# A change to a kernel

A Trainium2 kernel in raw Bass. Each change is traced through the code before it is run; then its result is given, and at the end why.

## The inputs

From the reference program:

~~~python
D_MODEL = 1024
BATCH = 1
SEQ = 128
DEPTH = 2
DEC_BATCH = 1
DEC_SEQ = 512
PAST_LEN = 128
GRID_W = 64
EPS = 1e-6
CONV_W = 512
CONV_K = 3
GLA_HEADS = 4
GLA_DK = 128
GLA_DV = 128
GLA_QK_W = GLA_HEADS * GLA_DK
GLA_W = GLA_HEADS * GLA_DV
GLA_RANK = 16
GLA_TAU = 16.0
GLA_CHUNK = 64
ATT_HEADS = 8
ATT_KV_HEADS = 2
ATT_GROUP = ATT_HEADS // ATT_KV_HEADS
HEAD_DIM = 64
ATT_W = ATT_HEADS * HEAD_DIM
KV_W = ATT_KV_HEADS * HEAD_DIM
WINDOW = 128
BLOCK = 128
ROPE_THETA = 10000.0
N_BRANCH = 3
BRANCH_W = 512
N_EXPERT_GROUPS = 4
EXPERTS_PER_GROUP = 4
N_EXPERTS = N_EXPERT_GROUPS * EXPERTS_PER_GROUP
TOP_K = 2
D_EXPERT = 256
SPLITS = (CONV_W, CONV_W, CONV_W, GLA_QK_W, GLA_QK_W, GLA_W, GLA_W, GLA_RANK, GLA_RANK, ATT_W, KV_W, KV_W, D_MODEL, D_MODEL, D_MODEL)
N_IN = sum(SPLITS)
NEG_INF = -1e30
kernel_name = "hybrid_diffusion_prefix_step"
_drawn_inputs = setup_inputs
def setup_inputs(seed: int = 0) -> dict:
    key = jax.random.key(seed)
    ks = jax.random.split(key, 27)
    D = D_MODEL
    def nrm(i, shape, scale):
        return jax.random.normal(ks[i], shape, jnp.float32) * scale
    return {
        "x_prompt": nrm(0, (BATCH, SEQ, D), 1.0),
        "x_sample": nrm(1, (DEC_BATCH, DEC_SEQ, D), 1.0),
        "state_gla": nrm(2, (DEC_BATCH, DEPTH, 2, GLA_HEADS, GLA_DK, GLA_DV), 0.5),
        "cache_k": nrm(3, (DEC_BATCH, DEPTH, PAST_LEN, ATT_KV_HEADS, HEAD_DIM), 1.0),
        "cache_v": nrm(4, (DEC_BATCH, DEPTH, PAST_LEN, ATT_KV_HEADS, HEAD_DIM), 1.0),
        "c": nrm(5, (DEC_BATCH, D), 1.0),
        "c_ctx": nrm(6, (D,), 1.0),
        "w_ada": nrm(7, (DEPTH, D, 6 * D), 0.5 * D ** -0.5),
        "b_ada": nrm(8, (DEPTH, 6 * D), 0.02),
        "norm1_g": 1.0 + nrm(9, (DEPTH, D), 0.02),
        "norm2_g": 1.0 + nrm(10, (DEPTH, D), 0.02),
        "w_in": nrm(11, (DEPTH, D, N_IN), D ** -0.5),
        "conv_w": nrm(12, (DEPTH, CONV_K, CONV_W), CONV_K ** -0.5),
        "gla_w_gate": nrm(13, (DEPTH, 2, GLA_RANK, GLA_QK_W), GLA_RANK ** -0.5),
        "gla_b_gate": 1.0 + nrm(14, (DEPTH, 2, GLA_QK_W), 0.5),
        "gla_norm_g": 1.0 + nrm(15, (DEPTH, GLA_W), 0.02),
        "attn_sink": nrm(16, (DEPTH, ATT_HEADS), 0.5),
        "w_branch": nrm(17, (DEPTH, N_BRANCH, BRANCH_W, D), BRANCH_W ** -0.5),
        "w_out": nrm(18, (DEPTH, D, D), D ** -0.5),
        "w_route_group": nrm(19, (DEPTH, D, N_EXPERT_GROUPS), D ** -0.5),
        "b_route_group": nrm(20, (DEPTH, N_EXPERT_GROUPS), 0.01),
        "w_route_expert": nrm(21, (DEPTH, D, N_EXPERTS), D ** -0.5),
        "b_route_expert": nrm(22, (DEPTH, N_EXPERTS), 0.01),
        "w_exp_gate": nrm(23, (DEPTH, N_EXPERTS, D, D_EXPERT), D ** -0.5),
        "w_exp_up": nrm(24, (DEPTH, N_EXPERTS, D, D_EXPERT), D ** -0.5),
        "w_exp_down": nrm(25, (DEPTH, N_EXPERTS, D_EXPERT, D), D_EXPERT ** -0.5),
        "final_norm_g": 1.0 + nrm(26, (D,), 0.02),
    }
def setup_inputs(seed=0):
    import zlib
    import numpy as np
    out = dict(_drawn_inputs(seed))
    spreads = {}
    factors = {'state_gla': 8.0,
     'cache_k': 3.459,
     'cache_v': 3.142,
     'norm2_g': 3.519,
     'gla_norm_g': 5.393,
     'attn_sink': 8.0,
     'b_route_group': 8.0,
     'b_route_expert': 8.0,
     'final_norm_g': 2.796}
    for name, (base, spread) in spreads.items():
        noise = np.random.default_rng([zlib.crc32(name.encode()), seed]).standard_normal(out[name].shape)
        drawn = base * np.exp(spread * noise) if base else spread * noise
        out[name] = jnp.asarray(drawn.astype(out[name].dtype))
    for name, factor in factors.items():
        out[name] = (out[name] * factor).astype(out[name].dtype)
    return out
~~~

## The kernel

This version passes the check below. Parts that the changes do not touch are left out, as marked.

~~~python
from contextlib import ExitStack
import numpy as np
import concourse.bass as bass
import concourse.mybir as mybir
F32 = mybir.dt.float32
F32R = mybir.dt.float32r
I32 = mybir.dt.int32
BF16 = mybir.dt.bfloat16
U32 = mybir.dt.uint32
ALU = mybir.AluOpType
ACT = mybir.ActivationFunctionType
AX = mybir.AxisListType
P = 128
DEPTH, D = 2, 1024
KC = D // P
SAMPLE, PROMPT = 512, 128
TOK = SAMPLE + PROMPT
TILES = TOK // P
# ... lines 19 to 36 left out
SET = 1
SPLITS = (CONV_W, CONV_W, CONV_W, HEADS * DK, HEADS * DK, HEADS * DV, HEADS * DV, RANK, RANK, AH * HD, KVH * HD, KVH * HD, D, D, D)
# ... lines 39 to 68 left out
def layer_items(l):
# ... lines 70 to 79 left out
    if l + 1 < DEPTH:
# ... lines 81 to 92 left out
ITEMS = [layer_items(l) for l in range(DEPTH)]
# ... lines 94 to 110 left out
for _name, _n in (("ident", P), ("rot", P), ("iota", P), ("strip", 4 * P), ("fwd", CHUNK),
# ... lines 112 to 119 left out
def shape_constants():
# ... lines 121 to 125 left out
    put("ident", np.eye(P))
# ... lines 127 to 147 left out
    put("tokid", np.stack([np.broadcast_to(r[:, None], (P, TILES)), np.broadcast_to(P * np.arange(TILES), (P, TILES))], -1).reshape(P, 2 * TILES))
# ... lines 149 to 160 left out
def build(nc, a, out_yp, out_ys, out_st, out_ck, out_cv):
    with ExitStack() as ctx:
        ctx.enter_context(nc.allow_non_contiguous_dma(reason="small vectors, one element per partition"))
        sems = []
        def sem(name):
            sems.append(ctx.enter_context(nc.semaphore(name)))
            return sems[-1]
# ... lines 168 to 171 left out
        def at(name, shape, dt, offset):
            return nc.alloc_sbuf_tensor_at(name, shape, dt, offset=offset)
# ... lines 174 to 179 left out
        ROW = 4 * TOK
        o_ht = room(2 * KC * ROW)
        o_yhi = room(12 * ROW)
        o_ylo = room(12 * ROW)
        o_w = room(2 * KC * ROW + 64)
# ... lines 185 to 200 left out
        info = own("info", [P, 2 * DEPTH + 2], I32)
# ... lines 202 to 205 left out
        ident, rot, iota, strip = (C(n) for n in ("ident", "rot", "iota", "strip"))
        tri_in = at("tri_in", [P, 2 * P], F32, o_ht)
        crow = at("crow", [2 * KC, P], F32, o_ht + 16 * P)
        eps = C("cst")[:, 0:1]
        one = C("cst")[:, 1:2]
        hT_hi = at("hT_hi", [P, KC, TOK], F32R, o_ht)
        hT_lo = at("hT_lo", [P, KC, TOK], F32R, o_ht + KC * ROW)
        yT_hi = at("yT_hi", [P, 12, TOK], F32R, o_yhi)
        yT_lo = at("yT_lo", [P, 12, TOK], F32R, o_ylo)
        zT_hi = at("zT_hi", [P, KC, TOK], F32R, o_w)
        zT_lo = at("zT_lo", [P, KC, TOK], F32R, o_w + KC * ROW)
        x = at("x", [P, TILES, D], F32, o_yhi)
        gt = at("gt", [P, 2, D], F32, o_yhi + 8 * ROW)
        raw_more = at("raw_more", [P, EXU - RAW, 1024], F32, o_ylo)
        modA = at("modA", [P, 2, D], F32, o_ylo)
        modB = at("modB", [P, 2, D], F32, o_ylo + 8192)
        hbuf = at("hbuf", [P, 2, D], F32, o_ylo + 16384)
        junk = at("junk", [P, D], F32, o_ylo + 24576)
        mrow = at("mrow", [P, 512], F32, o_m + 8192)
# ... lines 225 to 231 stand in the diff
        En = at("En", [P, 2, TOK], F32, o_w + 6 * ROW)
        asum = at("asum", [P, TILES, P], F32, o_w + 7 * ROW)
        osq = at("osq", [P, TILES, DV], F32, o_w + 6 * ROW)
        tv = at("tv", [P, TILES, P], F32, o_w + 8 * ROW)
        zb = at("zb", [P, 2, TOK], F32, o_w + 9 * ROW)
        sp_ = at("sp_", [P, 2, TOK], F32, o_w + 11 * ROW)
        E_ = at("E_", [P, 2, TOK], F32, o_w + 13 * ROW)
        upad = at("upad", [P, TOK + 4], F32, o_w + 15 * ROW)
        qs = at("qs", [P, TOK], F32, o_yhi + 7 * ROW)
        ks = at("ks", [P, TOK], F32, o_ylo + 7 * ROW)
        NST = SCH + 2
        st = [at("st0", [P, NST, DV], F32, o_yhi + 8 * ROW), at("st1", [P, NST, DV], F32, o_ylo + 8 * ROW)]
        attm = [at("attm0", [P, TILES, P], F32, o_yhi + 10 * ROW), at("attm1", [P, TILES, P], F32, o_ylo + 10 * ROW)]
        rgT = at("rgT", [P, TOK], F32, o_yhi + 11 * ROW)
        yb = at("yb", [P, TILES, DV], F32, o_ylo + 11 * ROW)
        tvT = at("tvT", [P, TOK], F32, o_ylo + 11 * ROW)
# ... lines 248 to 259 left out
        s_sb = at("s_sb", [P, 2, TILES, 4 * P], F32, o_w)
        tv_end = o_w + 9 * ROW
# ... lines 262 to 267 left out
        assert tv_end + KCOLS * 4 + 4096 + 4 * ROW <= o_w + 16 * ROW
        sg = at("sg", [P, 2, TOK], F32, o_m)
        zacc = at("zacc", [P, TOK], F32, o_m + 2 * ROW)
        zA = at("zA", [P, TOK], F32, o_m + 4 * ROW)
        h2T = at("h2T", [P, 2, KC, P], F32, o_ht)
        lgT = at("lgT", [P, TILES, P], F32, o_ht + 12288)
# ... lines 274 to 280 stand in the diff
        Hq = at("Hq", [P, TILES * NE, 8], BF16, o_ht + 21504)
        Lm = at("Lm", [P, TILES * NE, 16], BF16, o_ht + 22784)
        blk = at("blk", [P, NE, 16], F32, o_ht + 25344)
        vals = at("vals", [P, 1, 16], F32, o_ht + 26368)
        spr = at("spr", [P, 8, 16], F32, o_ht + 26432)
        slot_tab = at("slot_tab", [P, NE * 16 + P + NE], F32, o_m + 4 * ROW)
        block_m, spread_m, expert_m = slot_tab[:, 0:NE * 16], slot_tab[:, NE * 16:NE * 16 + P], slot_tab[:, NE * 16 + P:]
        xT_hi = at("xT_hi", [P, 2, KC, SLOTS], F32R, o_w)
        xT_lo = at("xT_lo", [P, 2, KC, SLOTS], F32R, o_w + 8192)
        hidT_hi = at("hidT_hi", [P, 2, 2, SLOTS], F32R, o_w + 16384)
        hidT_lo = at("hidT_lo", [P, 2, 2, SLOTS], F32R, o_w + 18432)
        hid = at("hid", [P, 2, FE], F32, o_w + 20480)
        hg = at("hg", [P, 2, FE], F32, o_w + 22528)
        yo = at("yo", [P, 2, D], F32, o_w + 24576)
# ... lines 295 to 340 left out
        ss, sd, rstd = small[:, 0:5], small[:, 5:10], small[:, 10:15]
# ... lines 342 to 344 left out
        ps = ctx.enter_context(nc.psum_tensor("ps", [P, 8, 512], F32))
        psf = ps[:, :, :].rearrange("p b c -> p (b c)")
        def pair(i, n=TOK, m=P):
            return psf[0:m, 1024 * i:1024 * i + n]
# ... lines 349 to 357 left out
        mod_d = nc.dram_tensor("mod_scratch", (2, ADA_BLOCKS, D), F32, kind="Internal").ap()
        x_d = nc.dram_tensor("x_scratch", (TOK, D), F32, kind="Internal").ap()
        h2_d = nc.dram_tensor("h2_scratch", (TOK, D), F32, kind="Internal").ap()
        zA_d = nc.dram_tensor("merge_scratch", (KC * P, TOK), F32, kind="Internal").ap()
        ye_d = nc.dram_tensor("expert_scratch", (ROUNDS * NE * SLOTS, D), F32, kind="Internal").ap()
        s_held = {e.engine: sem(f"held_{i}") for i, e in enumerate((nc.sync, nc.gpsimd, nc.scalar, nc.vector, nc.tensor))}
# ... lines 364 to 370 stand in the diff
        s_raw = [sem(f"raw_loaded{i}") for i in range(RAW)]
        s_rawx = [sem(f"raw_expert_loaded{i}") for i in range(EXU)]
        s_lay, s_lay2, s_lay3 = sem("layer_rows_loaded"), sem("layer_consts_loaded"), sem("rope_table_loaded")
# ... lines 374 to 377 left out
        s_sd, s_h, s_hps, s_hhi, s_hT = sem("norm_root"), sem("h_ready"), sem("h_transposed"), sem("hT_hi_ready"), sem("hT_ready")
# ... lines 379 to 407 left out
        s_yg = [gather_sem(f"token_rows_loaded{i}") for i in range(TILES)]
        r_first = sem("first_row_weighed")
        r_added = [sem(f"experts_added{i}") for i in range(TILES)]
        s_fy = sem("final_ready")
        s_fg, s_out, s_sto = sem("final_gain_loaded"), sem("outputs_stored"), sem("states_stored")
# ... lines 413 to 478 left out
        def rounds_before(eng, l):
# ... lines 480 to 482 left out
            return eng.value_load(info[0:1, ds(l * 2, 1)], min_val=1, max_val=5 * DEPTH)
# ... lines 484 to 497 left out
        def _(sp):
# ... lines 499 to 512 left out
            def load_ada(item):
                _, l, b, k = item
                j = SLOT[item]
                sp.dma_start(raw_slot(j), w_ada_u[ds(l * D + k * P, P), b * D:(b + 1) * D]).then_inc(raw_landed(j), 16)
# ... lines 517 to 522 left out
            def load_small(l):
# ... lines 524 to 530 left out
                sp.dma_start(sink[:, :], a["attn_sink"][ds(l, 1), :].broadcast_to([P, AH])).then_inc(s_lay2, 16)
# ... lines 532 to 535 left out
                sp.dma_start(b_rt[:, 0:NG], a["b_route_group"][ds(l, 1), :].broadcast_to([P, NG])).then_inc(s_lay2, 16)
                sp.dma_start(b_rt[:, NG:], a["b_route_expert"][ds(l, 1), :].broadcast_to([P, NE])).then_inc(s_lay2, 16)
# ... lines 538 to 567 left out
            for l in range(DEPTH):
                if l:
                    done = rounds_before(sp, l)
                for i, item in enumerate(ITEMS[l]):
# ... lines 572 to 574 left out
                        sp.wait_ge(r_lo, SET + (EXU if i < NEXT_V else RAW) + done * ROUND_UNITS - NEXT_V + i + 1)
                        hold(sp)
                    if l and i == 0:
                        for t in range(TILES):
                            sp.wait_ge(s_yg[t], 32 * l)
                    if l and i == NEXT_V:
                        sp.wait_ge(r_added[0], SET + l)
                    if item[0] == "ada":
                        load_ada(item)
                    elif item[0] == "rows":
                        load_rows(item[1], item[2], raw_slot(SLOT[item]), raw_landed(SLOT[item]))
                    else:
                        load_unit(l, item[2])
# ... lines 588 to 593 left out
                    if l == 0 and 0 <= i - CLEAR_AT < CLEARS:
                        n = (ROUNDS - 1) * NE * SLOTS // CLEARS
                        sp.dma_start(ye_d[NE * SLOTS + (i - CLEAR_AT) * n:NE * SLOTS + (i - CLEAR_AT + 1) * n, :].rearrange("(b r) d -> b (r d)", r=8),
                                     a["zeros"].rearrange("(o r) n -> o (r n)", o=1).broadcast_to([n // 8, 8 * D])).then_inc(s_clear, 16)
                if l + 1 < DEPTH:
                    sp.wait_ge(s_sd, SET + (l + 1) * 2 * TILES)
                    load_rows(l + 1, 0, junk, s_rows)
                sp.wait_ge(s_info, SET + l + 1)
                done = rounds_before(sp, l)
                now = rounds_now(sp, l)
# ... lines 604 to 609 stand in the diff
                    sp.wait_ge(r_lo, SET + EXU + g)
                    hold(sp)
                    def load(turn, j, e, q):
# ... lines 613 to 631 left out
                    def epilogue():
                        for q in (4, 5):
                            load(NE // 2 - 1, 6 + q, NE - 1, q)
                        for j in range(NEXT_V):
                            sp.wait_ge(r_lo, SET + g + NE // 2 * EXU + RAW + j + 1)
                            if l + 1 < DEPTH:
                                for kk in range(2):
                                    sp.dma_start(raw[:, j, 512 * kk:512 * kk + 512].rearrange("p (k n) -> p k n", k=1),
                                                 w_in_u[:, ds((l + 1) * KC + 2 * j + kk, 1), C_GV:C_GV + 512]).then_inc(s_rawx[j], 16)
                            else:
# ... lines 642 to 650 stand in the diff
                sp.dma_start(dst, x[:, t, :]).then_inc(s_out, 16)
            sp.wait_ge(s_out, SET + 16 * (TILES + 2 * DEPTH))
            sp.wait_ge(s_sto, SET + 16 * 2 * HEADS * DEPTH)
        @block.gpsimd
        def _(pool):
# ... lines 656 to 671 left out
            for l in range(DEPTH):
# ... lines 673 to 703 left out
                for t in range(TILES):
                    for k in range(2):
                        hold(pool)
                        nc.gpsimd.indirect_dma_start(
                            out=yg[t][:, k, :], out_offset=None, in_=ye_d,
                            in_offset=bass.IndirectOffsetOnAxis(ap=pos[:, k, t:t + 1].bitcast(U32), axis=0)).then_inc(s_yg[t], 16)
        @block.scalar
        def _(act):
            set_semaphores(act, 2)
            A = nc.scalar.activation
            xs = a["x_sample"].rearrange("b (t p) d -> p (b t) d", p=P)
            act.wait_ge(s_c0, SET + 32)
            A(crow[:, :], crow[:, :], ACT.Silu).then_inc(s_cond, 1)
            act.wait_ge(s_const, SET + 32)
            def root(t, done_):
                act.drain()
                A(junk[:, :], x[:, t, :], ACT.Square, accum_out=ss[:, t:t + 1])
                act.drain()
                A(sd[:, t:t + 1], ss[:, t:t + 1], ACT.Sqrt, bias=eps, scale=1.0 / D).then_inc(done_, 1)
            def weigh_first(l, t):
                act.wait_ge(s_yg[t], 32 * l)
                A(yg[t][:, 0, :], yg[t][:, 0, :], ACT.Copy, scale=wt1[:, t, :]).then_inc(r_first, 1)
# ... lines 726 to 730 left out
            def load_mod(dst, b, loaded):
                for g in range(2):
                    act.dma_start(dst[:, g, :], mod_d[g:g + 1, b, :].broadcast_to([P, D])).then_inc(loaded, 16)
            act.drain()
            A(g_ln[:, 0:1], eps, ACT.Sqrt)
            for l in range(DEPTH):
                def first_root(t):
                    if l:
                        act.wait_ge(r_added[t], SET + l)
# ... lines 740 to 745 stand in the diff
                    if t >= 2:
                        act.wait_ge(s_hT, SET + l * TILES + t - 1)
                    act.wait_ge(s_hps, SET + l * 2 * TILES + t + 1)
                    g = 0 if t < PT else 1
                    for k in range(KC // 2):
                        A(hbuf[:, t % 2, k * P:(k + 1) * P], pair(2 + t % 2, 1024)[:, k * P:(k + 1) * P], ACT.Identity,
                          bias=modT[:, k // 4, k % 4, g:g + 1], scale=modT[:, 2 + k // 4, k % 4, g:g + 1])
# ... lines 753 to 759 left out
                if l:
                    weigh_first(l, 0)
# ... lines 762 to 770 stand in the diff
                    act.wait_ge(s_hb, SET + l * TILES + t + 1)
                    nc.scalar.copy(hT_hi[:, :, t * P:(t + 1) * P], hbuf[:, t % 2, :].rearrange("p (k n) -> p k n", k=KC)).then_inc(s_hhi, 1)
                    if t + ahead < TILES:
# ... lines 774 to 779 stand in the diff
                        for d in range(2):
                            act.dma_start(w_gate[2 * RANK * d:2 * RANK * d + RANK, :], a["gla_w_gate"].rearrange(
                                "l d r n -> (l d r) n")[ds(l * 2 * RANK + d * RANK, RANK), :]).then_inc(s_lay2, 16)
# ... lines 783 to 799 left out
                def gla_softplus(h):
                    hh = l * HEADS + h
                    for d in range(2):
                        act.wait_ge(s_gzb, SET + hh * 2 + d + 1)
                        A(sp_[:, d, :], zb[:, d, :], ACT.Abs)
                    act.drain()
                    for d in range(2):
                        A(sp_[:, d, :], sp_[:, d, :], ACT.Exp, scale=-1.0)
                    act.drain()
                    for d in range(2):
                        A(sp_[:, d, :], sp_[:, d, :], ACT.Ln, bias=one).then_inc(s_gsp, 1)
                def gla_exps(h):
                    hh = l * HEADS + h
                    for d in range(2):
                        act.wait_ge(s_gcb, SET + hh * 2 + d + 1)
                        A(E_[:, d, :], cb[:, d, :], ACT.Exp, scale=1.0 / TAU)
                        A(En[:, d, :], cb[:, d, :], ACT.Exp, scale=-1.0 / TAU).then_inc(s_gE, 1)
                def gla_q(h):
# ... lines 818 to 820 left out
                    A(in_two(qs[:, :]), two(3), ACT.Copy, scale=float(DK) ** -0.5).then_inc(s_gqk, 1)
# ... lines 822 to 826 left out
                def gla_r(h):
# ... lines 828 to 830 left out
                    A(in_two(rgT[:, :]), two(3), ACT.Silu).then_inc(s_r, 1)
# ... lines 832 to 845 left out
                for h in range(HEADS):
# ... lines 847 to 858 left out
                    A(osq[:, :, :], pair(2).rearrange("p (t n) -> p t n", n=DV), ACT.Square).then_inc(s_gsq, 1)
                    act.wait_ge(s_gss, SET + hh + 1)
                    A(g_ln, g_ss, ACT.Ln, bias=eps, scale=1.0 / DV)
                    act.drain()
                    A(g_rs, g_ln, ACT.Exp, scale=-0.5).then_inc(s_grs, 1)
# ... lines 864 to 898 left out
                def gate_a(n, banks=3):
# ... lines 900 to 904 left out
                    A(in_two(sgA[:, :]), two(banks), ACT.Sigmoid).then_inc(s_sigA, 1)
# ... lines 906 to 908 left out
                def exps(p, b):
# ... lines 910 to 912 left out
                    for i in range(KVH):
                        j, hd = KVH * b + i, HEAD_OF[KVH * p + i]
                        A(s_sb[:, i, b, lo_:hi_], s_sb[:, i, b, lo_:hi_], ACT.Exp, bias=a_nm[:, j:j + 1], accum_out=a_rs[:, j:j + 1])
                        ins = A(a_es[:, j:j + 1], a_nm[:, j:j + 1], ACT.Exp, bias=sink[:, hd:hd + 1])
# ... lines 917 to 941 left out
                for n in range(KC):
# ... lines 943 to 946 left out
                    for i, what in enumerate(("mB", "mC")):
# ... lines 948 to 956 left out
                        A(in_two(sg[:, i, :]), two(merge_pair(n, 2 * i)), ACT.Sigmoid).then_inc(s_sig, 1)
# ... lines 958 to 965 left out
                A(g_ln[:, 0:1], eps, ACT.Sqrt)
# ... lines 967 to 974 left out
                def copy_h2(t):
                    act.wait_ge(s_hps, SET + (l * 2 + 1) * TILES + t + 1)
# ... lines 977 to 999 left out
                A(gex[:, :, :], gex[:, :, :], ACT.Exp)
                A(e21[:, :, :], e21[:, :, :], ACT.Exp).then_inc(s_gxe, 1)
# ... lines 1002 to 1006 left out
                with act.Fori(0, now) as r:
# ... lines 1008 to 1015 left out
                    def silu(turn, e, used):
                        act.wait_ge(r_used, SET + EX_SPL + g * ROUND_UNITS + turn * EXU + used)
                        A(hg[:, e % 2, :], ps[:, 4 + e % 2, 0:FE], ACT.Silu).then_inc(r_hg, 1)
# ... lines 1019 to 1044 left out
                    def epilogue():
                        result(NE // 2 - 1, 0)
                        result(NE // 2 - 1, 1)
                        for j in range(NEXT_V):
                            if l + 1 < DEPTH:
# ... lines 1050 to 1052 left out
                        if l + 1 == DEPTH:
# ... lines 1054 to 1056 left out
                A(g_ln[:, 0:1], eps, ACT.Sqrt)
            for t in range(2):
                weigh_first(DEPTH, t)
            for t in range(TILES):
                act.wait_ge(r_added[t], SET + DEPTH)
                root(t, s_sd)
                if t + 2 < TILES:
                    weigh_first(DEPTH, t + 2)
        @block.vector
        def _(dve):
# ... lines 1067 to 1070 left out
            def norm_tile(l, t):
                if t >= 2:
                    dve.wait_ge(s_hps, SET + (l * 2 + 1) * TILES + t - 1)
                    dve.wait_ge(s_h2s[t % 2], SET + 16 * (l * tiles_of(t) + t // 2))
                V.scalar_tensor_tensor(hbuf[:, t % 2, :], x[:, t, :], rstd[:, t:t + 1], modA[:, gl(t), :], ALU.mult, ALU.mult)
                dve.drain()
                V.tensor_tensor(hbuf[:, t % 2, :], hbuf[:, t % 2, :], modB[:, gl(t), :], ALU.add).then_inc(s_h, 1)
            def sum_rows(l, t):
                dve.wait_ge(s_yg[t], 32 * l)
                dve.wait_ge(r_first, SET + (l - 1) * TILES + t + 1)
                V.scalar_tensor_tensor(yg[t][:, 0, :], yg[t][:, 1, :], wt2[:, t, :], yg[t][:, 0, :], ALU.mult, ALU.add)
                dve.drain()
            def gate_rows(l, t):
                if t == 0:
                    dve.wait_ge(s_gtl, SET + 64 * l)
                V.tensor_tensor(yg[t][:, 0, :], yg[t][:, 0, :], gt[:, gl(t), :], ALU.mult)
                dve.drain()
            def add_experts(l, t):
                V.tensor_tensor(x[:, t, :], x[:, t, :], yg[t][:, 0, :], ALU.add).then_inc(r_added[t], 1)
# ... lines 1090 to 1096 left out
            for l in range(DEPTH):
# ... lines 1098 to 1117 left out
                        dve.drain()
                        ins = V.scalar_tensor_tensor(mrow[r, :], mrow[r, :], 1.0, rows_[r, 512:], ALU.add, ALU.mult)
                    ins.then_inc(s_mrow, 1)
# ... lines 1121 to 1133 stand in the diff
                        ins = V.tensor_scalar(hbuf[:, t % 2, k * P:(k + 1) * P], pair(2 + t % 2, 1024)[:, k * P:(k + 1) * P],
                                              modT[:, 2 + k // 4, k % 4, gl(t):gl(t) + 1], modT[:, k // 4, k % 4, gl(t):gl(t) + 1], ALU.mult, ALU.add)
                    ins.then_inc(s_hb, 1)
                if l:
                    add_rows(l, 0)
                    sum_rows(l, 0)
                    gate_rows(l, 0)
                    add_experts(l, 0)
# ... lines 1142 to 1148 stand in the diff
                        modulate_half(t)
                        if t + 2 < TILES:
                            sum_rows(l, t + 2)
# ... lines 1152 to 1159 stand in the diff
                    for t in range(TILES):
                        modulate_half(t)
# ... lines 1162 to 1168 stand in the diff
                for d in range(2):
                    V.memset(attm[d][:, :, :], 0.0)
# ... lines 1171 to 1189 left out
                def decayed(h):
                    hh = l * HEADS + h
                    for d in range(2):
# ... lines 1193 to 1198 left out
                        ev = E_[:, d, :].rearrange("p (n c) -> p n c", c=CHUNK)[:, :, last:last + 1].broadcast_to([P, NCH, CHUNK])
                        V.tensor_tensor(sp_[:, d, :].rearrange("p (n c) -> p n c", c=CHUNK), En[:, d, :].rearrange("p (n c) -> p n c", c=CHUNK),
                                        ev, ALU.mult).then_inc(s_gin, 1)
                def masked_scores(h):
                    hh = l * HEADS + h
                    for d in range(2):
                        dve.wait_ge(s_gatt, SET + hh * 2 + d + 1)
                        for o in (0, CHUNK):
                            c = slice(o, o + CHUNK)
                            m = C(("fwd", "bwd")[d])[c, :].bitcast(I32).rearrange("p (o c) -> p o c", o=1).broadcast_to([CHUNK, TILES, CHUNK])
# ... lines 1209 to 1316 left out
                def normalise(p, b):
# ... lines 1318 to 1322 left out
                    V.reciprocal(a_rd[:, j], a_rd[:, j])
# ... lines 1324 to 1380 left out
                for hf in range(2):
                    for t in range(TILES):
# ... lines 1383 to 1394 left out
                        if hf:
                            dve.wait_ge(s_sd, SET + (l * 2 + 1) * TILES + t + 1)
                            V.reciprocal(rstd[:, t:t + 1], sd[:, t:t + 1])
# ... lines 1398 to 1405 left out
                def bc(ap, n):
                    return ap.broadcast_to([P, ap.shape[1], n])
# ... lines 1408 to 1410 left out
                def per_row(ap, rows_):
                    return ap.rearrange("p (o n) -> p o n", o=1).broadcast_to([P, rows_, ap.shape[1]])
# ... lines 1413 to 1448 left out
                for k, Ek in enumerate((E1, E2)):
                    V.tensor_tensor((rtmp, rpos)[k][:, :, :], C("base").rearrange("p (o e) -> p o e", o=1).broadcast_to([P, TILES, NE]), Ek[:, :, :], ALU.mult)
# ... lines 1451 to 1457 left out
                V.reciprocal(pgrp[:, :, :], gsum[:, :, :])
                V.reciprocal(wt2[:, :, :], wt1[:, :, :])
# ... lines 1460 to 1467 left out
                V.tensor_tensor(cge[:, :], cmax[:, :].broadcast_to([P, 4]), C("thr"), ALU.is_gt)
# ... lines 1469 to 1488 left out
                with dve.Fori(0, now) as r:
# ... lines 1490 to 1496 left out
                    def own_blocks():
# ... lines 1498 to 1502 left out
                        V.tensor_tensor(spr[:, :, :], vals[:, :, :].broadcast_to([P, 8, 16]), spread_m.rearrange("p (h n) -> p h n", h=8), ALU.mult).then_inc(r_oh, 1)
# ... lines 1504 to 1506 left out
                    for e in range(EARLY):
                        V.tensor_tensor(onehot[:, e, :, :], iota.rearrange("p (o s) -> p o s", o=1).broadcast_to([P, TILES, SLOTS]),
                                        rkm[:, :, e:e + 1].broadcast_to([P, TILES, SLOTS]), ALU.is_equal).then_inc(r_oh, 1)
# ... lines 1510 to 1517 left out
                    V.tensor_tensor(Hm[:, :, :], iota[:, 0:P:16].rearrange("p (o h) -> p o h", o=1).broadcast_to([P, TILES * NE, 8]),
                                    rhi[:, :, :].broadcast_to([P, TILES * NE, 8]), ALU.is_equal)
                    V.tensor_tensor(Lm[:, :, :], iota[:, 0:16].rearrange("p (o n) -> p o n", o=1).broadcast_to([P, TILES * NE, 16]),
                                    rlo[:, :, :].broadcast_to([P, TILES * NE, 16]), ALU.is_equal)
                    dve.drain()
                    V.tensor_scalar(Hp[:, :, :], Hm[:, :, :], C("tokid")[:, 0:1], None, ALU.mult)
                    V.tensor_tensor(Hq[:, :, :].rearrange("p (t e) h -> p t (e h)", t=TILES), Hm[:, :, :].rearrange("p (t e) h -> p t (e h)", t=TILES),
                                    C("tokid").rearrange("p (t i) -> p t i", i=2)[:, :, 1:2].broadcast_to([P, TILES, P]), ALU.mult).then_inc(r_oh, 1)
                    def positions():
                        V.tensor_scalar(rkm[:, :, :], rkm[:, :, :], -float(SLOTS), None, ALU.add)
                        V.tensor_tensor(rge[:, :, :], rsel[:, :, :].rearrange("p k (t o) -> p (k t) o", o=1).broadcast_to([P, 2 * TILES, 4]),
# ... lines 1529 to 1581 left out
                    def epilogue():
                        turned_hidden(NE // 2 - 1, 1)
                        for j in range(NEXT_V):
                            if l + 1 < DEPTH:
                                dve.wait_ge(r_hi, SET + g * ROUND_UNITS + NE // 2 * EXU + j + 1)
                                V.tensor_tensor(lo_of(ring_of(j)), raw_slot(j), hi_of(ring_of(j)).bitcast(F32), ALU.subtract).then_inc(r_lo, 1)
                        if l + 1 == DEPTH:
# ... lines 1589 to 1592 left out
            sum_rows(DEPTH, 0)
            gate_rows(DEPTH, 0)
            add_experts(DEPTH, 0)
            for t in range(TILES):
                more = t + 1 < TILES
                if more:
                    sum_rows(DEPTH, t + 1)
                dve.wait_ge(s_sd, SET + DEPTH * 2 * TILES + t + 1)
                V.reciprocal(rstd[:, t:t + 1], sd[:, t:t + 1])
                if more:
                    gate_rows(DEPTH, t + 1)
                dve.drain()
                if t == 0:
                    dve.wait_ge(s_fg, SET + 16)
                V.scalar_tensor_tensor(x[:, t, :], x[:, t, :], rstd[:, t:t + 1], fgain[:, :], ALU.mult, ALU.mult).then_inc(s_fy, 1)
                if more:
                    add_experts(DEPTH, t + 1)
        @block.tensor
        def _(pe):
            pe.sem_inc(r_used, EX_SPL)
            set_semaphores(pe, 4)
            mm = nc.tensor.matmul
            tr = nc.tensor.transpose
# ... lines 1616 to 1619 left out
            def feature(l, what, n, b, act_pair, nk=KC, m=P, chunk0=0, chunks=None):
# ... lines 1621 to 1623 left out
                for k in chunks or range(nk):
                    for i, (w, h) in enumerate(passes(ring)):
                        for c in range(2):
                            ins = mm(ps[0:m, 2 * b + c, 0:HT], w[:, k * m:(k + 1) * m], act_pair[h][:, chunk0 + k, HT * c:HT * (c + 1)],
# ... lines 1628 to 1630 left out
            def tokens(l, what, n, act_pair, bank, tile_done=None):
# ... lines 1632 to 1634 left out
                for kk in range(2):
                    k = 2 * j + kk
                    cols = slice(512 * kk, 512 * kk + 512)
                    for t in range(TILES):
                        for i, (w, h) in enumerate(passes(ring)):
                            ins = mm(ps[:, bank(t), :], act_pair[h][:, k, t * P:(t + 1) * P], w[:, cols],
# ... lines 1641 to 1644 left out
            def ada_quad(l, p, k):
# ... lines 1646 to 1650 left out
                for c in range(4):
                    rows_ = raw_slot(SLOT["ada", l, 2 * p + c // 2, k])[:, 512 * (c % 2):512 * (c % 2) + 512]
                    ins = mm(ps[32 * c:32 * c + 2, ada_bank(l, p), :], condT[:, k, :], rows_, start=(k == 0), stop=(k == KC - 1))
# ... lines 1654 to 1657 left out
            tr(ps[:, 1, 0:2 * KC], crow[:, :], ident[0:2 * KC, 0:2 * KC]).then_inc(s_cond, 1)
            pe.wait_ge(s_cond, SET + 3)
            pe.wait_ge(s_init, SET + 1)
            for l in range(DEPTH):
# ... lines 1662 to 1668 left out
                def mod_columns():
                    pe.wait_ge(s_mrow, SET + l * ADA_PAIRS + 1)
                    for j in range(4):
                        for c in range(4):
                            r = slice(32 * c, 32 * c + 2)
# ... lines 1674 to 1685 stand in the diff
                    if t == PT:
                        pe.wait_ge(s_v, SET + l * TILES + 1)
                    for j in units:
                        if t == 0 and l == 0:
                            pe.wait_ge(s_split, SET + j + 1)
                        for kk in range(2):
                            for q, (w, h) in enumerate(passes(ring_of(j))):
                                ins = mm(ps[:, t % PT, :], hT[h][:, 2 * j + kk, t * P:(t + 1) * P], w[:, 512 * kk:512 * kk + 512],
# ... lines 1694 to 1713 left out
                def gate_logits(h):
                    for c in range(2):
                        for d in range(2):
                            r = slice(2 * RANK * d, 2 * RANK * d + RANK)
                            ins = mm(ps[:, 2 * d + c, 0:HT], w_gate[r, h * DK:(h + 1) * DK], lrT[r, HT * c:HT * (c + 1)], start=True, stop=True)
                            if c:
                                ins.then_inc(s_gz, 1)
                def gla_scores(h):
                    hh = l * HEADS + h
                    for d in range(2):
# ... lines 1724 to 1728 left out
                        for t in range(TILES):
                            ins = tr(psf[:, 1024 * (2 + d) + t * P:1024 * (2 + d) + (t + 1) * P], sp_[:, d, t * P:(t + 1) * P], ident)
# ... lines 1731 to 1735 left out
                        for t in range(TILES):
                            cs = slice(t * P, (t + 1) * P)
                            ins = mm(psf[:, 1024 * d + t * P:1024 * d + (t + 1) * P], En[:, d, cs], cb[:, d, cs], start=True, stop=True)
                        ins.then_inc(s_gatt, 1)
                def gla_state_sums(h):
# ... lines 1741 to 1743 left out
                    for d in range(2):
                        def both(d_, t):
                            for q in range(2):
                                o = CHUNK * q
                                ins_ = mm(state_sum(d_, 2 * t + q), zb[o:o + CHUNK, d_, t * P:(t + 1) * P],
# ... lines 1749 to 1757 left out
                def gla_out(h):
# ... lines 1759 to 1761 left out
                    for t in range(TILES):
                        dst = ps[:, 4 + t // 4, (t % 4) * DV:(t % 4 + 1) * DV]
                        mm(dst, asum[:, t, :], v_sb[:, h, t, :], start=True, stop=False, skip_group_check=True)
                        for d in range(2):
                            for n in (2 * t, 2 * t + 1):
# ... lines 1767 to 1773 left out
                                ins = mm(dst[o:o + CHUNK, :], cb[:, d, n * CHUNK:(n + 1) * CHUNK], st[d][:, i, :], start=False, stop=(d == 1),
                                         skip_group_check=True)
                    ins.then_inc(s_go, 1)
                def gla_turn(h):
                    hh = l * HEADS + h
                    pe.wait_ge(s_gy, SET + hh + 1)
                    for t in range(TILES):
                        ins = tr(psf[:, t * P:(t + 1) * P], yb[:, t, :], ident)
# ... lines 1782 to 1792 left out
                for t in range(TILES):
                    ins = tr(psf[:, 3072 + t * P:3072 + (t + 1) * P], tvT[:, t * P:(t + 1) * P], ident)
# ... lines 1795 to 1823 left out
                def rotate(j):
# ... lines 1825 to 1831 left out
                    mm(ps[:, 0, :], rot, qraw[:, 0:SAMPLE], start=True, stop=True).then_inc(s_rot, 1)
# ... lines 1833 to 1840 left out
                def scores(p, b):
# ... lines 1842 to 1857 left out
                    for to, from_, m in parts:
                        for i in range(KVH):
                            rows = slice(HD * i, HD * (i + 1))
                            ins = mm(ps[:, score_bank(i, b), to:to + m], qT[rows, p % 2, b * P:(b + 1) * P], kT[rows, from_:from_ + m], start=True, stop=True)
                    ins.then_inc(s_sc, 1)
                def turn(p, b):
# ... lines 1864 to 1869 left out
                    for j in range(ktiles(b)):
                        for i in range(KVH):
                            ins = tr(ps[:, 2 + i, j * P:(j + 1) * P], s_sb[:, i, b, lo_ + j * P:lo_ + (j + 1) * P], ident)
                    ins.then_inc(s_pt, 1)
                def weigh(p, b):
# ... lines 1875 to 1882 left out
                    for j, v in enumerate(vals):
                        for i in range(KVH):
                            o = HD * i
                            dst = ps[o:o + HD, 4, 0:P] if b == PT else ps[o:o + HD, 5, b * P:(b + 1) * P]
                            ins = mm(dst, v[:, o:o + HD], pT[:, i, j * P:(j + 1) * P], start=(j == 0), stop=(j == len(vals) - 1))
# ... lines 1888 to 1890 left out
                tr(ps[:, 5, 0:P], ckd[:, :], ident)
                tr(ps[:, 5, P:2 * P], qraw[:, SAMPLE:], ident).then_inc(s_kt, 1)
# ... lines 1893 to 1948 left out
                def out_tile(t):
# ... lines 1950 to 1953 left out
                    for i in range(4):
# ... lines 1955 to 1958 left out
                        for kk in range(2):
                            for q, (w, h) in enumerate(passes(ring_of(u))):
                                ins = mm(ps[:, 5 + t % 2, :], zT[h][:, 2 * j + kk, t * P:(t + 1) * P], w[:, 512 * kk:512 * kk + 512],
# ... lines 1962 to 1966 left out
                def turn_h2(t):
# ... lines 1968 to 1972 left out
                    for k in range(KC):
                        ins = tr(psf[:, 1024 * (t % 2) + k * P:1024 * (t % 2) + (k + 1) * P], hbuf[:, t % 2, k * P:(k + 1) * P], ident)
                    ins.then_inc(s_hps, 1)
                def route(t):
# ... lines 1977 to 1979 left out
                    for k in range(KC):
                        c = k % 4
                        ins = mm(ps[32 * c:32 * c + 32, 4, 0:P], w_rt[:, k, :], h2T[:, t % 2, k, :], start=(k < 4), stop=(k >= 4))
                    ins.then_inc(s_lt, 1)
                def fold(t):
# ... lines 1985 to 1987 left out
                    mm(ps[:, 6, t * 32:t * 32 + NG + NE], lgT[:, t, :], C("fold"), start=True, stop=True).then_inc(s_rl, 1)
                for t in range(TILES):
# ... lines 1990 to 1992 left out
                    if t >= 3:
                        route(t - 3)
                        if l + 1 < DEPTH:
                            ada_quad(l + 1, 0, t - 3)
                def first_quads(k0, k1):
                    if l + 1 < DEPTH:
# ... lines 1999 to 2011 left out
                for t in range(TILES + 1):
                    for i in range(min(t + 1, TILES)):
                        ins = mm(ps[:, 6, t * NE:(t + 1) * NE], tri_b[:, 0:P] if i == t else tri_b[:, P:], Em[:, i, :], start=(i == 0), stop=(i == min(t, TILES - 1)))
# ... lines 2015 to 2020 left out
                with pe.Fori(0, now) as r:
# ... lines 2022 to 2035 left out
                    def spread_slots():
                        pe.wait_ge(r_oh, SET + g * 4 + 4)
                        mm(ps[:, 6, 256:256 + NE], spr[:, :, :].rearrange("p h n -> p (h n)"), expert_m, start=True, stop=True).then_inc(r_idx, 1)
# ... lines 2039 to 2103 left out
    ins = {n: nc.dram_tensor(f"in_{n}", v.shape, F32, kind="ExternalInput").ap() for n, v in arrays.items()}
# ... lines 2105 to 2108 left out
~~~

## The check

Each version is built for the chip and then run in the instruction-level simulator with its race detector on. The run must end, and the outputs must be finite and agree with the reference within bounds. A version can fail by a data race, a semaphore race, a deadlock, NaN or inf, wrong values, a read of memory that it has not written, or a refusal by the build. The simulator fills memory that was never written with NaN and refuses most reads of bytes that still belong to an earlier tile.

## Change 1, to the kernel above

~~~diff
--- before.py
+++ after.py
@@ -225,7 +225,6 @@
         w_more = at("w_more", [P, 2, 1024], F32R, o_m)
         w_v3 = at("w_v3", [P, 2, 1024], F32R, o_w + 32768)
         w_lr = at("w_lr", [P, 2, KC * LRW], F32R, o_w + 21504)
-        diag = at("diag", [P, 2, P], F32, o_w + 20480)
         otmp = at("otmp", [P, 2, 512], F32, o_ht + 8192)
         v_sb = at("v_sb", [P, HEADS, TILES, DV], F32, o_w)
         cb = at("cb", [P, 2, TOK], F32, o_w + 4 * ROW)
@@ -274,7 +273,8 @@
         xg = at("xg", [P, 2, D], F32, o_ht + 8192)
         yg = [raw[:, 4:6, :], at("yg1", [P, 2, D], F32, o_ylo), at("yg2", [P, 2, D], F32, o_ylo + 8192),
               at("yg3", [P, 2, D], F32, o_w + 12288), at("yg4", [P, 2, D], F32, o_w + 24576)]
-        fgain = at("fgain", [P, D], F32, o_ylo + 16384)
+        x_scaled = lambda l, t: yg[t][:, 1, :] if l else yg[3 + t % 2][:, t // 2 % 2, :]
+        fgain = at("fgain", [P, D], F32, o_ylo + 24576)
         onehot = at("onehot", [P, EARLY, TILES, SLOTS], BF16, o_ht + 16384)
         Hm = at("Hm", [P, TILES * NE, 8], BF16, o_ht + 18944)
         Hp = at("Hp", [P, TILES * NE, 8], BF16, o_ht + 20224)
@@ -364,7 +364,7 @@
         s_x0, s_c0 = [sem(f"x_loaded_first{i}") for i in range(2)], sem("cond_loaded")
         s_rows = sem("next_mod_rows_loaded")
         s_mT, s_clear = sem("mod_columns_projected_copied"), sem("later_rounds_cleared")
-        s_dg, s_hb = sem("rstd_diagonal_ready"), sem("h_half_modulated")
+        s_dg, s_xr, s_hb = sem("rstd_ready"), sem("x_scaled"), sem("h_half_modulated")
         s_vt = sem("v_tile_projected")
         s_out_tile = sem("projected_tile")
         s_const, s_init, s_cond = sem("consts_loaded"), sem("init_done"), sem("cond_ready")
@@ -604,6 +604,8 @@
                 for i in range(2):
                     sp.wait_ge(s_h2s[i], SET + 16 * tiles_of(i) * (l + 1))
                 sp.wait_ge(s_hps, SET + (l + 1) * 2 * TILES)
+                if l + 1 == DEPTH:
+                    sp.dma_start(fgain[:, :], a["final_norm_g"].rearrange("(o d) -> o d", o=1).broadcast_to([P, D])).then_inc(s_fg, 16)
                 hold(sp)
                 with sp.Fori(0, now) as r:
                     g = (done + r) * ROUND_UNITS
@@ -642,9 +644,6 @@
                                 hold(sp)
                                 sp.sem_inc(s_rawx[j], 32)
                     expert_steps(sp, prologue, step, epilogue)
-            for t in range(TILES):
-                sp.wait_ge(s_yg[t], 32 * DEPTH)
-            sp.dma_start(fgain[:, :], a["final_norm_g"].rearrange("(o d) -> o d", o=1).broadcast_to([P, D])).then_inc(s_fg, 16)
             for t in range(TILES):
                 sp.wait_ge(s_fy, SET + t + 1)
                 dst = out_ys[0, t * P:(t + 1) * P, :] if t < PT else out_yp[0]
@@ -740,6 +739,11 @@
                     else:
                         act.wait_ge(s_x0[int(t >= 2)], SET + (48 if t >= 2 else 32))
                     root(t, s_sd)
+                def scale_rows(t):
+                    act.wait_ge(s_dg, SET + l * TILES + t + 1)
+                    if l == 0 and t >= 4:
+                        act.wait_ge(s_hps, SET + t - 3)
+                    A(x_scaled(l, t), x[:, t, :], ACT.Copy, scale=rstd[:, t:t + 1]).then_inc(s_xr, 1)
                 def modulate_half(t):
                     if t == 0:
                         act.wait_ge(s_mT, SET + 2 * l + 2)
@@ -762,9 +766,12 @@
                     weigh_first(l, 1)
                 first_root(0)
                 if l:
+                    scale_rows(0)
                     weigh_first(l, 2)
                 else:
                     first_root(1)
+                    scale_rows(0)
+                    scale_rows(1)
                 ahead = 1 if l else 2
                 for t in range(TILES):
                     modulate_half(t)
@@ -774,6 +781,8 @@
                         first_root(t + ahead)
                     if l and t + 3 < TILES:
                         weigh_first(l, t + 3)
+                    if t + ahead < TILES:
+                        scale_rows(t + ahead)
                     if t == PT:
                         if l:
                             act.dma_start(x_d.rearrange("(t p) d -> p t d", p=P), x[:, :, :]).then_inc(s_xsav, 16)
@@ -1121,13 +1130,9 @@
                 def mod_columns():
                     dve.wait_ge(s_mT, SET + 2 * l + 1)
                     V.tensor_copy(modT[:, :, :, :], ps[:, 0:4, 0:8].rearrange("p c (j g) -> p c j g", j=4)).then_inc(s_mT, 1)
-                def rstd_diagonal(t):
+                def first_rstd(t):
                     dve.wait_ge(s_sd, SET + l * 2 * TILES + t + 1)
-                    V.reciprocal(rstd[:, t:t + 1], sd[:, t:t + 1])
-                    dve.drain()
-                    if t >= 2:
-                        dve.wait_ge(s_hps, SET + l * 2 * TILES + t - 1)
-                    V.tensor_scalar(diag[:, t % 2, :], ident, rstd[:, t:t + 1], None, ALU.mult).then_inc(s_dg, 1)
+                    V.reciprocal(rstd[:, t:t + 1], sd[:, t:t + 1]).then_inc(s_dg, 1)
                 def modulate_half(t):
                     dve.wait_ge(s_hps, SET + l * 2 * TILES + t + 1)
                     for k in range(KC // 2, KC):
@@ -1142,7 +1147,7 @@
                     mod_columns()
                     sum_rows(l, 1)
                     for t in range(TILES):
-                        rstd_diagonal(t)
+                        first_rstd(t)
                         if t + 1 < TILES:
                             gate_rows(l, t + 1)
                             add_experts(l, t + 1)
@@ -1152,8 +1157,8 @@
                         dve.drain()
                         hT_low(t)
                 else:
-                    rstd_diagonal(0)
-                    rstd_diagonal(1)
+                    first_rstd(0)
+                    first_rstd(1)
                     add_rows(l, 0)
                     mod_columns()
                     dve.drain()
@@ -1162,7 +1167,7 @@
                         dve.drain()
                         hT_low(t)
                         if t + 2 < TILES:
-                            rstd_diagonal(t + 2)
+                            first_rstd(t + 2)
                 dve.drain()
                 if l:
                     dve.wait_ge(s_xsav, SET + 16 * l)
@@ -1674,12 +1679,11 @@
                             ins = mm(ps[:, c, 2 * j:2 * j + 2], mrow[r, j * P:(j + 1) * P], ident[r, 32 * c:32 * c + 2], start=True, stop=True)
                     ins.then_inc(s_mT, 1)
                 def turn_x(t):
-                    pe.wait_ge(s_dg, SET + l * TILES + t + 1)
+                    pe.wait_ge(s_xr, SET + l * TILES + t + 1)
                     if t >= 2:
                         pe.wait_ge(s_hT, SET + l * TILES + t - 1)
                     for k in range(KC):
-                        ins = mm(psf[:, 1024 * (2 + t % 2) + k * P:1024 * (2 + t % 2) + (k + 1) * P], x[:, t, k * P:(k + 1) * P], diag[:, t % 2, :],
-                                 start=True, stop=True)
+                        ins = tr(psf[:, 1024 * (2 + t % 2) + k * P:1024 * (2 + t % 2) + (k + 1) * P], x_scaled(l, t)[:, k * P:(k + 1) * P], ident)
                     ins.then_inc(s_hps, 1)
                 def v_tile(t, units=range(4)):
                     pe.wait_ge(s_hT, SET + l * TILES + t + 1)
~~~

### Trace

1. Hunks in order.
- `diag` at o_w+20480 is removed.
- `x_scaled` is added. For l=0 it is the halves of yg3/yg4, and for l=1 it is `yg[t][:, 1, :]`. `fgain` moves from o_ylo+16384 to o_ylo+24576.
- `s_xr` is a new semaphore. `s_dg` now counts the reciprocals.
- SP issues the `fgain` load before the last layer's rounds. The late load and its `s_yg` waits go.
- ACT gains `scale_rows`, called at t=0 (and 1 for l=0), then at t+ahead.
- DVE `rstd_diagonal` becomes `first_rstd`, in both branches.
- PE `turn_x` waits `s_xr` and transposes `x_scaled` with `ident`, into the same banks 4..7.

2. Transposes. `tr(psf[...], x_scaled(l, t)[:, k*P:(k+1)*P], ident)` has F32 input and F32 output, 128x128, with `ident` F32. Eight blocks fill 1024 columns at 1024*(2+t%2). Mathematically x times diag(rstd) transposed equals (rstd*x) transposed, so `modulate_half` sees the same thing. Reuse of the bank pair at t=2 is held by `s_hT, SET + l*TILES + 1`, which is kept. This closes.

3. Counts. `s_dg` gains 5 per layer from `first_rstd(t)`. `scale_rows(t)` waits SET+5l+t+1, and `s_xr` gains 5 per layer with PE waiting SET+5l+t+1. Every tile is scaled once: for l=0, t=0,1 before the loop and then 2,3,4 at trips 0,1,2; for l=1, t=0 before and then 1..4 at trips 0..3. After the start only DVE's `first_rstd` raises `s_dg` and only ACT's `scale_rows` raises `s_xr`, each in its own engine's order, so neither semaphore is ambiguous.

4. Deadlock? In layer 0, trip 0 of ACT runs `modulate_half(0)` (needs `s_hps` 1, so PE needs `s_xr` 1, issued already), copies hT_hi, roots tile 2, then `scale_rows(2)` waits `s_dg` 3. DVE `first_rstd(2)` comes after `hT_low(0)`, whose inputs ACT has already issued. In layer 1, trip 0 ACT waits `s_dg` for tile 1. DVE does `first_rstd(0)`, then gate and add of tile 1, then the rest of trip 0, then `first_rstd(1)`. ACT's `first_root(1)` precedes its own `scale_rows(1)`. No cycle appears. The added `weigh_first` calls were there before, in front of the scaling.

5. Layer 0 buffers. ROW is 2560. yg3 is o_w+12288..20480 and yg4 is o_w+24576..32768. Tiles 0..4 take yg3[0], yg4[0], yg3[1], yg4[1], yg3[0]. Tile 4 overwrites what PE read for tile 0, and `act.wait_ge(s_hps, SET + t - 3)` is SET+1, which tile 0's last transpose raises. The reuse closes. v_sb ends at o_w+10240 and w_v3 starts at o_w+32768. w_lr starts at o_w+21504; LRW is left out, and 48 columns would end exactly at 24576.

6. Layer 1: who else touches `yg[t][:, 1, :]`? `sum_rows` on DVE reads it, followed by a drain, before `first_rstd(t)` raises `s_dg`; ACT writes after `s_dg`. That pair is ordered. The gathers into yg finished before `sum_rows`.

7. But yg[0] is `raw[:, 4:6, :]`, so x_scaled(1, 0) is raw slot 5. SP frees those slots with `if l and i == NEXT_V: sp.wait_ge(r_added[0], SET + l)`. `r_added[0]` is raised by `add_experts(1, 0)`, once x tile 0 is summed. Only after that do ACT `first_root(0)`, DVE `first_rstd(0)`, ACT `scale_rows(0)` and PE `turn_x(0)` run. Formerly the last use of raw[:, 4:6] was `gate_rows`/`add_experts`, which the wait covers. Now a write and a PE read of slot 5 come after the wait, and the diff adds no SP wait on `s_hps` or `s_xr`. If an item lands in slot 5 soon after i = NEXT_V, its DMA and ACT's write have nothing between them. SLOT and lines 572-574 are left out, so which item takes slot 5 is not shown; the guard itself says the slots from there on are refilled. This is a probable race, and possibly corrupted weights.

8. `fgain` at o_ylo+24576, 4096 bytes. That is exactly `junk = at("junk", [P, D], F32, o_ylo + 24576)`. Who uses junk after the load? The load waits `s_hps, SET + (l+1)*2*TILES`, so the layer's own roots are done. The `load_rows(l + 1, 0, junk, s_rows)` line runs only when l+1 < DEPTH. If EXU-RAW is 6, raw_more covers o_ylo up to +24576 and misses it.

9. The final phase: ACT runs `act.wait_ge(r_added[t], SET + DEPTH)` then `root(t, s_sd)`, whose first operation is `A(junk[:, :], x[:, t, :], ACT.Square, ...)`. So root(0) writes squares of tile 0 over the gain. Is the DMA at least ordered before that write? Its completion goes to `s_fg`. The printed waiter is DVE, `if t == 0: dve.wait_ge(s_fg, SET + 16)`, and this stands after its wait on `s_sd` for root(0), thus after ACT's write. ACT's chain through `r_added[0]`, `s_yg[0]` and `r_first` holds no `s_fg`. Other SP loads issued later and waited for do help where they run on the same SDMA engines: the Trainium skill's DMA page says completion is not FIFO per issuing engine, but an SDMA engine's semaphore increment lands only after every earlier write from that engine. ACT waits for SP's later 128-partition expert loads in the rounds, so the DMA write and ACT's Square write of the same 4096 bytes are ordered.

10. Values at that spot: DVE's `scalar_tensor_tensor(x, x, rstd, fgain)` for tile 0 comes after root(0) through `s_sd`. Normally the load landed long before, so it multiplies by x² instead of the gain. For tile 1, root(1) waits `r_added[1]`, issued on DVE after tile 0's read, and tile 1's product waits root(1). Each tile therefore reads its own squares: wrong in every tile. Formerly fgain was at +16384 in hbuf, away from junk, so this is new.

11. `fgain` against the remaining layer-1 readers: the preceding junk writes are tied through `s_sd`, DVE `s_h` and PE `s_hps`, so the load does not race backwards.

12. Weighing. The earliest candidate is raw slot 5 in layer 1, a data race. The certain printed fault is fgain sharing bytes with junk: wrong products. If slot 5's pair is unordered, a detector meets it before outputs are compared; otherwise wrong values would be the result. The forecast is a data race.

Verdict before the run: it fails with a data race (chance of passing: 3 in 100).

### Result

The version failed with a data race.

~~~text
RaceCondition: Single-core race (core 0)
WRITE(raw_49) without proper synchronization with prior op READ(raw_49) which is PE instruction #5276, but this WRITE is only synchronized with PE instructions through #5259. The current op is SDMA packets on HWDGE queue of SP (qSPDynamicHW) engines 0,1,2,3,4,5,6,7,8,9,10,11,12,13,14,15 (#392 on engine 0).
Prior Instruction I-14028 :  PE Matmult wait:S[x_scaled]>=7 out=[dt.float32@ps_set+2048:[[4096, 128], [1, 128]]] in=[dt.float32@con_52_set:[[1080, 128], [1, 128]], dt.float32@raw_49_set+5120:[[6144, 128], [1, 128]]] start_tensor_calc=True stop_tensor_calc=True is_transpose=True tile_size=(128, 128) tile_position=(0, 0) 
Current Instruction I-971 :  SP DMACopy out=[dt.float32@raw_49_set+5120:[[6144, 128], [128, 8], [1, 128]]] in=[dt.float32@in_w_in_set+7635456:[[7456, 128], [954368, 8], [1, 128]]] queue=qSPDynamicHW mode=Copy oob_is_err=True cce_op=AluOpType.bypass single_packet=False ant_dge_precooked=True  update:S[raw_loaded5]+=16
~~~

## Trying a fix

Step 7 found it: x_scaled>=7 is SET + TILES + 1, layer 1's tile 0; raw_49+5120 is slot 5, which SP refills after `r_added[0]` alone. SP must also wait for `turn_x(0)`. The final roots' `junk` overlaps `fgain` (steps 8 to 10) and is mended too.

~~~diff
--- before.py
+++ after.py
@@ -580,4 +580,5 @@
                     if l and i == NEXT_V:
                         sp.wait_ge(r_added[0], SET + l)
+                        sp.wait_ge(s_hps, SET + l * 2 * TILES + 1)
                     if item[0] == "ada":
                         load_ada(item)
@@ -715,7 +716,7 @@
             A(crow[:, :], crow[:, :], ACT.Silu).then_inc(s_cond, 1)
             act.wait_ge(s_const, SET + 32)
-            def root(t, done_):
+            def root(t, done_, squares=junk):
                 act.drain()
-                A(junk[:, :], x[:, t, :], ACT.Square, accum_out=ss[:, t:t + 1])
+                A(squares[:, :], x[:, t, :], ACT.Square, accum_out=ss[:, t:t + 1])
                 act.drain()
                 A(sd[:, t:t + 1], ss[:, t:t + 1], ACT.Sqrt, bias=eps, scale=1.0 / D).then_inc(done_, 1)
@@ -1069,5 +1070,5 @@
             for t in range(TILES):
                 act.wait_ge(r_added[t], SET + DEPTH)
-                root(t, s_sd)
+                root(t, s_sd, hbuf[:, 0, :])
                 if t + 2 < TILES:
                     weigh_first(DEPTH, t + 2)
~~~

`s_hps` at SET + 11 means that slot 5 has been transposed. A deadlock would need that transpose to depend on a later load; PE #5259 to #5276 leaves room only for the 16 `mod_columns` matmuls, so none is likely. The final squares go to `hbuf`, whose bytes the expert loads have left once `r_added[0]` is raised, and `fgain` stays whole. The remaining risk is a left-out user of the `junk` bytes during the rounds. Chance of passing: 85 in 100.

The patched version passed the check.

The pass confirms the `s_hps` wait as a cure for the race; the patched version was not run on a chip. In layer 1, SP's loads from `NEXT_V` on now await tile 0's transposes. The kept `r_added[0]` wait is implied by the new one. That only `mod_columns` fits before #5276, and that `hbuf` is free, rest partly on left-out lines. No run tested the `hbuf` edit alone.

## Why change 1 failed

The deciding rule comes from the code: a buffer may be refilled only after its last reader. In the kernel before the change `turn_x` read `x` and `diag`, and the last use of yg[0] was `add_experts`, so SP's guard sufficed. A chip would be harmed: DMA and PE run independently, and weights could replace the rows being transposed.

The trace in hindsight. The forecast was right. Step 7 found the fault; it spelled out the clash with ACT's write, while the message names PE's read. It rested on left-out SLOT and guard lines, and the result settles that slot 5 is indeed refilled there. One statement is too strong. Step 4 speaks of added `weigh_first` calls in front of the scaling, but the change adds none, and in layer 1 `scale_rows(0)` stands before `weigh_first(l, 2)`; the finding of no deadlock does not rest on it. Step 12 ranked the `fgain` overlap as the certain fault and left slot 5 a candidate. The overlap follows from the printed offsets, but the failing run stopped before it; the patched version avoids it by sending the final squares to `hbuf`.

To carry over. When a change puts a new intermediate in a recycled load buffer, find the wait that lets the next DMA refill it, and check that this wait follows the new last reader and not the old one.
